# A change to a kernel

A Trainium2 kernel in raw Bass. Each change is traced through the code before it is run; then its result is given, and at the end why.

## The inputs

From the reference program:

~~~python
D_MODEL = 2048
BATCH = 1
SEQ = 256
DEPTH = 1
N_META = 16
CONV_W = D_MODEL // 2
N_CONV_GROUPS = 16
CONV_K = 3
RWKV_W = D_MODEL // 2
HEAD_N = 64
N_RWKV_HEADS = RWKV_W // HEAD_N
DECAY_LORA = 96
AAA_LORA = 96
GATE_LORA = 256
D_FF = 5632
FFN_K = 3
RMS_EPS = 1e-6
GN_EPS = 64e-5
DECAY_SCALE = math.exp(-0.5)
CONV_COLS = 3 * CONV_W
RWKV_COLS = 3 * RWKV_W + DECAY_LORA + AAA_LORA + GATE_LORA
IN_COLS = CONV_COLS + RWKV_COLS
N_MIXERS = 4
HEAD_DIM = 64
N_HEADS = D_MODEL // HEAD_DIM
N_KV_HEADS = N_HEADS // 4
GQA_GROUP = N_HEADS // N_KV_HEADS
WINDOW = 128
Q_BLOCK = 128
DIFF_HEADS = D_MODEL // (2 * HEAD_DIM)
DIFF_V_DIM = 2 * HEAD_DIM
HGRN_HEAD_DIM = 128
HGRN_HEADS = D_MODEL // HGRN_HEAD_DIM
HGRN_CHUNK = 64
IDX_HEADS = 16
IDX_DIM = 64
TOPK_MAX = 256
CONV_WIDTH = 3
NUM_BUCKETS = 32
MAX_DISTANCE = 128
N_SWA = len(range(0, DEPTH, N_MIXERS))
N_DIFF = len(range(1, DEPTH, N_MIXERS))
N_HGRN = len(range(2, DEPTH, N_MIXERS))
SWA_IN = sum(SWA_SPLITS)
def setup_inputs(seed=0):
    out = dict(first_inputs(seed))
    for name, value in second_inputs(seed + 1).items():
        if name != "x":
            out[name + "_2"] = value
    return out
def setup_inputs(seed=0):
    import zlib
    import numpy as np
    out = dict(_drawn_inputs(seed))
    spreads = {}
    factors = {'w_decay_up': 8.0, 'k_k': 7.489, 'ln_x_b': 3.223, 'swa_sinks_2': 5.346}
    for name, (base, spread) in spreads.items():
        noise = np.random.default_rng([zlib.crc32(name.encode()), seed]).standard_normal(out[name].shape)
        drawn = base * np.exp(spread * noise) if base else spread * noise
        out[name] = __import__('jax').numpy.asarray(drawn.astype(out[name].dtype))
    for name, factor in factors.items():
        out[name] = (out[name] * factor).astype(out[name].dtype)
    return out
~~~

## The kernel

This version passes the check below. Parts that the changes do not touch are left out, as marked.

~~~python
import math
from contextlib import ExitStack
import numpy as np
import concourse.bass as bass
from concourse import mybir
F32 = mybir.dt.float32
F32R = mybir.dt.float32r
ALU = mybir.AluOpType
ACT = mybir.ActivationFunctionType
P = 128
D = 2048
KT = D // P
SEQ = 256
N_META = 16
L = SEQ + N_META
# ... lines 16 to 18 left out
RT = RW // P
HEAD = 64
# ... lines 21 to 49 left out
C = 64
CHUNK_LENGTHS = [64, 64, 64, 64, 16]
LEVELS = [6, 6, 6, 6, 4]
SLOTS_OF = [["gram", "turn"] + [part + str(l) for l in range(1, LEVELS[c]) for part in "PJ"] + ["update", "output"]
# ... lines 54 to 81 left out
for _ab in WEAVE:
    _parts = []
    for _k in _ab:
        _parts.append(range(_n, _n + _k))
        _n += _k
    WEAVE_FILL.append(_parts)
    WEAVE_USED.append([[WEAVE_FIRST + x // 2 for x in part if x % 2] for part in _parts])
# ... lines 89 to 100 left out
def program(nc, d):
    with ExitStack() as ctx:
        def sem(name):
            return ctx.enter_context(nc.semaphore(name))
# ... lines 105 to 124 left out
        LENT = base[0] - 4 * L
# ... lines 126 to 144 left out
        pe1 = region("pe1", [P, RT, C + 1], 108032)
        pinv = region("pinv", [P, RT, C], 110112)
        fac = [region("fac0", [P, RT, 2, C], 112160), region("fac1", [P, RT, 2, C], 116256)]
        bk = region("bk", [P, RT, 2, C], 120352)
        lmask = region("lmask", [P, 6, C], 124448)
        gmask = region("gmask", [P, 2, C], 125984)
        identc = region("identc", [P, C], 126496)
# ... lines 152 to 154 left out
        kn = region("kn", [P, RT, L], 8704)
# ... lines 156 to 166 left out
        def chunk_buffer(name):
            t = region(name, [P, RT, C], _o[0])
            _o[0] += 4 * RT * C
            return t
        ga, gak, grb, grk = chunk_buffer("ga"), chunk_buffer("gak"), chunk_buffer("grb"), chunk_buffer("grk")
        am = [chunk_buffer("am0"), chunk_buffer("am1")]
        ub, vb, bt, kt = chunk_buffer("ub"), chunk_buffer("vb"), chunk_buffer("bt"), chunk_buffer("kt")
# ... lines 174 to 178 left out
        tt = at("tt", [P, RT, C], F32, LENT)
        tn = at("tn", [P, RT, C], F32, LENT + 4 * RT * C)
        qb = at("qb", [P, RT, C], F32, LENT + 8 * RT * C)
        zb = at("zb", [P, RT, C], F32, LENT + 12 * RT * C)
        st = region("st", [P, RT, C], 52224)
# ... lines 184 to 187 left out
        ysq = [region("ysq", [P, RT, C], 95200)] * 3 + [kt, bt]
# ... lines 189 to 203 left out
        bias = region("bias", [P, N_HEADS, SEQ], 80896)
        yy = region("yy", [P, KT, 2, SEQ], 113664, F32R)
        y2h, y2l = yy[:, :, 0], yy[:, :, 1]
        SINKW = 2 * (QB + 1) + QB
        sc = region("sc", [P, 2, 2, SINKW], 146432)
        pr = region("pr", [P, 2, 2, SINKW], 152608)
        pt = region("pt", [P, 2, 6, QB], 158784)
        _o = [LENT + 16 * L]
        small = []
        for name, shape in (("sinks", [P, N_HEADS]), ("nsinks", [P, N_HEADS]), ("negmax", [P, 2, 2, 2]),
                            ("rowsum", [P, 2, 2, 2]), ("rdenom", [P, 2, 2, 2])):
            small.append(at(name, shape, F32, _o[0]))
            _o[0] += 4 * int(np.prod(shape[1:]))
        sinks, nsinks, negmax, rowsum, rdenom = small
        mix2 = region("mix2", [P, KT, SEQ], 52224)
        ps = ctx.enter_context(nc.psum_tensor("ps", [P, 8, 512], F32))
        landed = [sem(f"landed{i}") for i in range(RING)]
        high_ready, low_ready, chunk_used = sem("high_ready"), sem("low_ready"), sem("chunk_used")
        vec_landed, consts, h_again, lora_landed = sem("vec_landed"), sem("consts"), sem("h_again"), sem("lora_landed")
        h_landed = [sem(f"h_landed{i}") for i in range(8)]
        vec_rest, spare_ready = sem("vec_rest"), sem("spare_ready")
        bias_stored, bias_landed, erow_ready, sinks_landed = (sem("bias_stored"), sem("bias_landed"),
                                                              sem("erow_ready"), sem("sinks_landed"))
        bias_mm = sem("bias_mm")
        x_high, x_low, h_ready = sem("x_high"), sem("x_low"), sem("h_ready")
        sq_ready, sq_added = sem("sq_ready"), sem("sq_added")
        last_sq, gained, eps_ready = sem("last_sq"), sem("gained"), sem("eps_ready")
        column_ready, row_done, row_again = sem("column_ready"), sem("row_done"), sem("row_again")
        tile_done = sem("tile_done")
        ss_done, root_ready, rstd_ready = sem("ss_done"), sem("root_ready"), sem("rstd_ready")
        group_read = sem("group_read")
        cv_ready, sg_ready, av_ready, act_high, act_low = (sem("cv_ready"), sem("sg_ready"), sem("av_ready"),
                                                           sem("act_high"), sem("act_low"))
        dve_step, z_edge_zero = sem("dve_step"), sem("z_edge_zero")
        yv_ready, y_high, y_low = sem("yv_ready"), sem("y_high"), sem("y_low")
        z_ready = sem("z_ready")
        stored, second_ready = sem("stored"), sem("second_ready")
        pre_act, pre_dve, pre_pe = sem("pre_act"), sem("pre_dve"), sem("pre_pe")
        exp_ready, fac_ready, bk_ready, zeroed = sem("exp_ready"), sem("fac_ready"), sem("bk_ready"), sem("zeroed")
        gram_done, k_masked, b_masked = sem("gram_done"), sem("k_masked"), sem("b_masked")
        k_turned, am_turned, vb_turned, b_turned = (sem("k_turned"), sem("am_turned"), sem("vb_turned"),
                                                    sem("b_turned"))
        kt_ready, vb_ready, bt_ready, tn_ready, tt_ready = (sem("kt_ready"), sem("vb_ready"), sem("bt_ready"),
                                                            sem("tn_ready"), sem("tt_ready"))
        am_ready, q_done, q_ready, dn_done, dt_done = (sem("am_ready"), sem("q_done"), sem("q_ready"), sem("dn_done"),
                                                       sem("dt_done"))
        z_done, zb_ready, u_done, u_ready, s_done, st_ready, y_done, y_ready = (
            sem("z_done"), sem("zb_ready"), sem("u_done"), sem("u_ready"), sem("s_done"), sem("st_ready"),
            sem("y_done"), sem("y_ready"))
        keys_ready, bonus_keys_ready, bonus_done, bonus_ready = (sem("keys_ready"), sem("bonus_keys_ready"),
                                                                 sem("bonus_done"), sem("bonus_ready"))
        centered, ysq_ready, spread_done, yroot_ready = (sem("centered"), sem("ysq_ready"), sem("spread_done"),
                                                         sem("yroot_ready"))
        yn_ready, yg_ready, gup_landed, taps_done = sem("yn_ready"), sem("yg_ready"), sem("gup_landed"), sem("taps_done")
        ups_ready = sem("ups_ready")
        v_turned, vt_ready, q_first = sem("v_turned"), sem("vt_ready"), sem("q_first")
        nsinks_ready, sink_ready, s_ready, sc_ready, p_ready, sum_ready, pn_ready = (
            sem("nsinks_ready"), sem("sink_ready"), sem("s_ready"), sem("sc_ready"), sem("p_ready"), sem("sum_ready"),
            sem("pn_ready"))
        p_turned, pt_ready, o_done, o_high, o_low = (sem("p_turned"), sem("pt_ready"), sem("o_done"),
                                                     sem("o_high"), sem("o_low"))
        G0, n = {}, 0
        for name, groups, _ in PROJECTIONS:
            G0[name] = n
            n += groups
        scratch = nc.dram_tensor("bias_rows", [N_HEADS, 384], F32, kind="Internal").ap()
        def vcol(name, i):
            return vec[:, bass.ds(VEC[name] + i, 1)]
        def over(ap, tiles):
            return ap.unsqueeze(1).broadcast_to([ap.shape[0], tiles, ap.shape[1]])
        SUMS = [("w_in", L), ("w_out", LG), ("gate_up", LG), ("down", SEQ),
                ("in2", SEQ), ("out2", SEQ), ("up2", SEQ), ("down2", SEQ)]
        SUM = {name: s for s, (name, _) in enumerate(SUMS)}
        TOKENS = dict(SUMS)
        OUTPUTS = ("w_out", "down", "out2", "down2")
        POST_GAIN = {"w_out": "g_post_mix", "down": "g_post_ffn", "out2": "norm1", "down2": "norm3"}
        WIDE = ("down", "out2", "down2")
# ... lines 281 to 295 left out
        N_RC = len(CHUNK_LENGTHS)
        T0 = [sum(CHUNK_LENGTHS[:c]) for c in range(N_RC)]
        LAST = N_RC - 1
        TA = T0[LAST - 1]
        TILE_HALF = [slice(0, 4), slice(4, 8)]
        def level(c, l):
            return sum(LEVELS[:c]) + l + 1
        def inner(c, l):
            return sum(LEVELS[:c]) - c + l
        def turned_level(c, l):
            return sum(LEVELS[:c]) - c + l + 1
        def not_last(c, l):
            return sum(LEVELS[:c]) - 2 * c + l
        def bank(b):
            return ps[:, b, :].rearrange("p (f t) -> p f t", f=RT)
        def grams(b):
            return ps[:, b:b + 2, :].rearrange("p b (f x t) -> p (b f) x t", f=4, x=2)
        HEAD_ROWS = [slice(0, HEAD), slice(HEAD, P)]
        block = ctx.enter_context(nc.Block())
        @block.sync
        def _(sp):
            def tiles_in(j):
                sp.dma_start(h[:, 2 * j:2 * j + 2, :], d["ht"][:, 2 * j:2 * j + 2, :]).then_inc(h_landed[j], 16)
            constants = [(ones, "ones", consts), (table, "table", consts), (onehot, "onehot", consts),
                         (maskrow, "maskrow", consts), (ident, "ident", consts), (bones, "bones", consts),
                         (aup, "aup", lora_landed), (wdu, "wdu", lora_landed), (reset, "reset", lora_landed),
                         (lmask, "lmask", lora_landed), (gmask, "gmask", lora_landed), (identc, "identc", lora_landed),
# ... lines 323 to 357 left out
        def _(pool):
# ... lines 359 to 365 left out
            for s, (name, n) in enumerate(SUMS):
# ... lines 367 to 391 left out
                for c, m in enumerate(CHUNK_LENGTHS):
# ... lines 393 to 395 left out
                    if c:
                        pool.wait_ge(b_turned, c)
                    if m < C:
                        pool.memset(bk[:], 0.0).then_inc(zeroed, 1)
                        pool.wait_ge(zeroed, 1)
                    pool.tensor_tensor(bk[:, :, 0, 0:m], b_[:, :, t0:t0 + m], pinv[:, :, 0:m], ALU.mult).then_inc(bk_ready, 1)
                    pool.wait_ge(bk_ready, 2 * c + 1)
                    pool.tensor_tensor(bk[:, :, 1, 0:m], z[:, 4:12, 1 + t0:1 + t0 + m], pinv[:, :, 0:m],
# ... lines 404 to 406 left out
        def _(act):
            def high(n, slot):
# ... lines 409 to 415 left out
                act.activation(wh[:, slot], raw[:, slot], ACT.Copy).then_inc(high_ready, 1)
# ... lines 417 to 427 left out
            def take_root(name):
                act.wait_ge(ss_done, SUM[name] + 1)
                if name in OUTPUTS:
# ... lines 431 to 437 left out
                    act.activation(rstd_post[:, 0:n], ps[:, 2, 0:n], ACT.Copy).then_inc(rstd_ready, 1)
# ... lines 439 to 442 left out
            def x_tile(name, k, t0, gain):
                n = TOKENS[name]
                act.activation(x_halves(name)[0][:, k, 0:n], h[:, k, t0:t0 + n], ACT.Copy, scale=vcol(gain, k)).then_inc(x_high, 1)
# ... lines 446 to 468 left out
            def mix_group(name, g, src, n):
# ... lines 470 to 481 left out
                if name in WIDE:
                    b = 4 * (g % 2)
                    act.wait_ge(chunk_used, FIRST[name] + (g + 1) * CHUNKS[name])
                    act.activation(second[:], ps[:, b:b + 4, SEQ:2 * SEQ], ACT.Copy).then_inc(second_ready, 1)
# ... lines 486 to 489 left out
                for k in range(4 * g, 4 * g + 4):
                    act.activation(src[:, k, :], src[:, k, :], ACT.Copy, scale=vcol(POST_GAIN[name], k)).then_inc(gained, 1)
            def kept(name):
                return min(FIRST[name] + 4 * CHUNKS[name] + RING - 1, N_CHUNKS)
            def plain(name, evacuate, skipped=0, stops={}, ahead=0, late=0):
                first, per = FIRST[name], CHUNKS[name]
                for g in range(skipped, GROUPS[name]):
# ... lines 497 to 505 left out
                    head = min(count, 1)
                    highs(start, head, start % RING)
                    if g and g - 1 not in stops:
                        evacuate(g - 1)
                    if count - head > 8:
                        more(start + head, count - head)
                    else:
                        highs(start + head, count - head, (start + head) % RING)
# ... lines 514 to 535 left out
            act.wait_ge(z_ready, 1)
# ... lines 537 to 561 left out
            act.activation(rkr[:], kn[:], ACT.Square).then_inc(pre_act, 1)
# ... lines 563 to 579 left out
            def refill(s):
                g = ENDED.get(s - 2)
                if g in (9, 12):
                    half = (g - 9) // 3
                    act.wait_ge(yv_ready, half + 1)
                    act.activation(ych[:, TILE_HALF[half]], bg[:], ACT.Copy).then_inc(y_high, 1)
                for n in USED[s]:
                    high(n + RING, n % RING)
            def squares_of_y(c):
                n, t0, b = CHUNK_LENGTHS[c], T0[c], bank(7)
                act.wait_ge(centered, c + 1)
                act.activation(ysq[c][:, :, 0:n], b[:, :, 0:n], ACT.Square)
                act.activation(kn[:, :, t0:t0 + n], b[:, :, 0:n], ACT.Copy).then_inc(ysq_ready, 1)
            def spread_of_y(c):
                n = CHUNK_LENGTHS[c]
                act.wait_ge(spread_done, c + 1)
                act.activation(ysq[c][:, :, 0:n], bank(7)[:, :, 0:n], ACT.Sqrt, scale=1.0 / HEAD,
                               bias=gn_eps[:, 0:1]).then_inc(yroot_ready, 1)
            def gates(half):
                act.wait_ge(pre_pe, 7 + half)
                act.wait_ge(bk_ready, 2 * N_RC)
                act.activation(gate[:, TILE_HALF[half]], ps[:, 0:4, 0:LG], ACT.Copy)
                for f in range(4 * half, 4 * half + 4):
                    last = act.activation(gatew[:, f], ps[:, f % 4, 0:LG], ACT.Copy, scale=vcol("ln_w", f))
                last.then_inc(pre_act, 1)
            for c in range(N_RC):
                n, t0 = CHUNK_LENGTHS[c], T0[c]
                refill(SLOT[c, "gram"])
                if c < LAST:
                    act.wait_ge(k_turned, c + 1)
                    act.activation(kt[:], bank(6), ACT.Copy).then_inc(kt_ready, 1)
                act.wait_ge(vb_turned, c + 1)
                act.activation(vb[:], bank(4), ACT.Copy).then_inc(vb_ready, 1)
                if c < LAST:
                    act.wait_ge(b_turned, c + 1)
                    act.activation(bt[:], bank(5), ACT.Copy).then_inc(bt_ready, 1)
                refill(SLOT[c, "turn"])
                for l in range(1, LEVELS[c]):
                    act.wait_ge(q_done, inner(c, l))
                    act.activation(qb[:], bank(4), ACT.Copy).then_inc(q_ready, 1)
                    if l == 1:
                        act.wait_ge(z_done, c + 1)
                        act.activation(zb[:], bank(7), ACT.Copy).then_inc(zb_ready, 1)
                    if l == 2 and c:
                        squares_of_y(c - 1)
                    if l == 3 and c:
                        spread_of_y(c - 1)
                    if l == 2 and c < LAST:
                        decays(c + 1)
                    if c == LAST and l >= 2:
                        gates(l - 2)
                    refill(SLOT[c, f"P{l}"])
                    refill(SLOT[c, f"J{l}"])
                act.wait_ge(u_done, c + 1)
# ... lines 634 to 640 stand in the diff
                    act.dma_start(gup[:], d["gup"]).then_inc(gup_landed, 16)
            act.wait_ge(yg_ready, 1)
            act.activation(yrh[:, :, 0:TA - TG], yg[:, :, 0:TA - TG], ACT.Copy).then_inc(y_high, 1)
            squares_of_y(LAST)
            refill(SLOT[LAST, "center"])
            spread_of_y(LAST)
            refill(SLOT[LAST, "var"])
            act.wait_ge(yg_ready, 2)
            act.activation(yrh[:, :, TA - TG:LG], yg[:, :, TA - TG:LG], ACT.Copy).then_inc(y_high, 1)
            act.dma_start(h[:], d["ht"]).then_inc(h_again, 16)
            plain("w_out", lambda g: mix_group("w_out", g, mix, LG), ahead=4, late=4)
            take_root("w_out")
            def residual_tile(name, k, t0, gain, base):
                act.wait_ge(h_ready, base + k + 1)
                x_tile(name, k, t0, gain)
            def feed_forward(name, block2):
                first = FIRST[name]
                P0 = PAIRS if block2 else 0
                def gated(p):
                    if not (isinstance(p, int) and p + P0 == 0):
                        act.wait_ge(av_ready, p + P0)
                    act.wait_ge(cv_ready, p + P0 + 1)
                    act.activation(sg[:], cv[:], ACT.Silu).then_inc(sg_ready, 1)
                def activated(p):
                    act.wait_ge(av_ready, p + P0 + 1)
                    act.activation(acth[:, bass.ds(p * 4, 4), :], av[:], ACT.Copy).then_inc(act_high, 1)
                def low_halves(p, half):
                    act.wait_ge(chunk_used, p * 16 + (first + 8 + 8 * half))
                    act.wait_ge(group_read, p * 2 + (G0[name] + half - 1))
                    act.wait_ge(rstd_ready, SUM[name] + 1)
                    act.activation(ups[half][:], ps[:, 4 * half:4 * half + 4, SEQ:2 * SEQ], ACT.Copy).then_inc(ups_ready, 1)
                def pair(p):
                    if block2:
                        highs(p * 16 + (first + 12), 1)
                        low_halves(p, 0)
                        highs(p * 16 + (first + 13), 2, 1)
# ... lines 677 to 705 left out
            act.activation(vt[:], ps[:, 6:8, :], ACT.Copy).then_inc(vt_ready, 1)
# ... lines 707 to 719 left out
            def turn_out(i):
# ... lines 721 to 723 left out
                act.activation(pt[:, i % 2].rearrange("p t q -> p (t q)"),
                               ps[:, 6:8, :].rearrange("p b n -> p (b n)")[:, 0:6 * QB], ACT.Copy).then_inc(pt_ready, 1)
            def out_high(i):
                act.wait_ge(o_done, i + 1)
                act.activation(y2h[:, i], ps[:, 7, SEQ:2 * SEQ], ACT.Copy).then_inc(o_high, 1)
# ... lines 729 to 749 left out
        def _(dve):
# ... lines 751 to 801 left out
            def plain(name, evacuate, skipped=0, stops={}, middles={}, ahead=0, late=0):
                first, per = FIRST[name], CHUNKS[name]
                for g in range(skipped, GROUPS[name]):
# ... lines 805 to 812 left out
                    head = min(count, 1)
                    lows(start, head, start % RING)
                    if g and g - 1 not in stops:
                        evacuate(g - 1)
                    if count - head > 8:
                        more(start + head, count - head)
                    elif g in middles:
                        lows(start + head, 3, (start + head) % RING)
                        middles[g]()
                        lows(start + head + 3, count - head - 3, (start + head + 3) % RING)
                    else:
                        lows(start + head, count - head, (start + head) % RING)
# ... lines 825 to 853 left out
            def z_shift(g):
                dve.wait_ge(group_read, g + 1)
                if g:
                    dve.wait_ge(z_ready, g)
# ... lines 858 to 863 left out
                last.then_inc(z_ready, 1)
            def keys():
                dve.wait_ge(z_ready, 3)
                for f in range(RT):
                    last = dve.tensor_scalar(kn[:, f], z[:, 4 + f, 1:L + 1], vcol("k_k", f), None, ALU.mult)
# ... lines 869 to 886 left out
            def inverse_lengths(c, half):
                n, t0 = CHUNK_LENGTHS[c], T0[c]
                part = rkr[:, TILE_HALF[half], t0:t0 + n]
                dve.wait_ge(pre_act, 9)
                dve.tensor_scalar(part, part, 1e-12, None, ALU.max).then_inc(dve_step, 1)
                dve.wait_ge(dve_step, steps.add())
                dve.reciprocal(part, part).then_inc(dve_step, 1)
                steps.add()
            def unit_keys(c):
                n, t0 = CHUNK_LENGTHS[c], T0[c]
                dve.wait_ge(dve_step, steps.n)
                dve.scalar_tensor_tensor(kn[:, :, t0:t0 + n], kn[:, :, t0:t0 + n], -1.0, rkr[:, :, t0:t0 + n], ALU.mult,
                                         ALU.mult).then_inc(dve_step, 1)
                dve.wait_ge(dve_step, steps.add())
                dve.scalar_tensor_tensor(b_[:, :, t0:t0 + n], kn[:, :, t0:t0 + n], -1.0, b_[:, :, t0:t0 + n], ALU.mult,
                                         ALU.mult).then_inc(keys_ready, 1)
            def factors(c):
# ... lines 904 to 907 left out
                if n < C:
                    dve.memset(dst[:, :, :, n:C], 0.0)
                dve.tensor_copy(pend[:, c], pe1[:, :, n])
                dve.tensor_tensor(dst[:, :, 0, 0:n], kn[:, :, t0:t0 + n], pe1[:, :, 0:n], ALU.mult)
# ... lines 912 to 954 left out
            def conv_read(s):
# ... lines 956 to 958 left out
                half, part = divmod(g - 7, 3)
                dve.wait_ge(chunk_used, 8 * (g + 1))
                if part == 2:
# ... lines 962 to 965 left out
                else:
                    if half:
                        dve.wait_ge(taps_done, half)
                    dve.tensor_tensor((hg if part else cg)[:], ps[:, 0:4, 0:LG + 2], over(rstd[:, TG - 2:L], 4),
                                      ALU.mult).then_inc(group_read, 1)
            def conv_rest(s):
                for age in range(4):
# ... lines 973 to 975 left out
                    half, part = divmod(g - 7, 3)
                    if part == 1 and age == 0:
# ... lines 978 to 980 left out
                    elif part == 1 and age == 1:
# ... lines 982 to 986 left out
                    elif part == 1:
# ... lines 988 to 998 left out
                    elif part == 2 and age == 0:
# ... lines 1000 to 1002 left out
                    elif part == 2 and age == 2:
# ... lines 1004 to 1012 left out
            def level_matrix(c, l):
                if l == 2:
                    dve.wait_ge(tt_ready, level(c, 0))
                dve.tensor_tensor(am[l % 2][:], ga[:], over(lmask[:, l], RT), ALU.mult).then_inc(am_ready, 1)
            def bonus_keys(c):
                now = slice(1 + T0[c], 1 + T0[c] + CHUNK_LENGTHS[c])
                zr = z[:, 12:20, now]
# ... lines 1020 to 1022 left out
                dve.tensor_tensor(zr, zr, z[:, 4:12, now], ALU.mult).then_inc(bonus_keys_ready, 1)
            def bonuses(c, b):
                n, now = CHUNK_LENGTHS[c], slice(1 + T0[c], 1 + T0[c] + CHUNK_LENGTHS[c])
                dve.wait_ge(bonus_done, c + 1)
                dve.tensor_tensor(z[:, 20:28, now], z[:, 20:28, now], bank(b)[:, :, 0:n], ALU.mult).then_inc(bonus_ready, 1)
            def inverse_spread(c, half):
                part = ysq[c][:, TILE_HALF[half], 0:CHUNK_LENGTHS[c]]
                dve.wait_ge(yroot_ready, c + 1)
                dve.reciprocal(part, part).then_inc(dve_step, 1)
                steps.add()
            def unit_y(c):
                n, t0 = CHUNK_LENGTHS[c], T0[c]
                dve.wait_ge(dve_step, steps.n)
                dve.tensor_tensor(kn[:, :, t0:t0 + n], kn[:, :, t0:t0 + n], ysq[c][:, :, 0:n], ALU.mult).then_inc(yn_ready, 1)
# ... lines 1037 to 1044 left out
            def gated(t0, t1, units):
                out = yg[:, :, t0 - TG:t1 - TG]
                dve.wait_ge(yn_ready, units)
                dve.tensor_tensor(out, kn[:, :, t0:t1], gatew[:, :, t0 - TG:t1 - TG], ALU.mult).then_inc(dve_step, 1)
                dve.wait_ge(dve_step, steps.add())
                dve.tensor_tensor(out, out, z[:, 20:28, 1 + t0:1 + t1], ALU.add).then_inc(yg_ready, 1)
            for c in range(N_RC):
# ... lines 1052 to 1056 left out
                dve.tensor_tensor(gak[:], grams(6)[:, :, 0], over(gmask[:, 0], RT), ALU.mult)
                dve.tensor_tensor(grk[:], grams(6)[:, :, 1], over(gmask[:, 1], RT), ALU.mult).then_inc(k_masked, 1)
                dve.wait_ge(gram_done, 2 * c + 2)
                dve.tensor_tensor(am[0][:], grams(4)[:, :, 0], over(lmask[:, 0], RT), ALU.mult).then_inc(am_ready, 1)
                dve.tensor_copy(ga[:], grams(4)[:, :, 0]).then_inc(dve_step, 1)
                ga_step = steps.add()
                dve.tensor_tensor(grb[:], grams(4)[:, :, 1], over(gmask[:, 1], RT), ALU.mult).then_inc(b_masked, 1)
                if c == 0:
                    z_shift(6)
                dve.wait_ge(am_ready, level(c, 0))
                dve.tensor_tensor(tt[:], am[0][:], over(identc[:], RT), ALU.add).then_inc(tt_ready, 1)
# ... lines 1068 to 1072 left out
                dve.wait_ge(am_turned, c + 1)
                dve.tensor_tensor(tn[:], bank(7), over(identc[:], RT), ALU.add).then_inc(tn_ready, 1)
                if c:
                    bonus_keys(c - 1)
                if c == LAST:
                    bonus_keys(c)
                refill(s)
                for l in range(1, LEVELS[c]):
# ... lines 1081 to 1084 left out
                    if l == 3 and c < LAST:
# ... lines 1086 to 1097 left out
                    if l < LEVELS[c] - 1:
                        dve.wait_ge(dn_done, not_last(c, l))
                        dve.wait_ge(tn_ready, turned_level(c, l - 1))
                        dve.tensor_tensor(tn[:], tn[:], bank(5), ALU.add).then_inc(tn_ready, 1)
                    dve.wait_ge(dt_done, inner(c, l))
                    dve.wait_ge(tt_ready, level(c, l - 1))
                    dve.tensor_tensor(tt[:], tt[:], bank(6), ALU.add).then_inc(tt_ready, 1)
                    if c and l == 3:
                        inverse_spread(c - 1, 0)
                    if 0 < c < LAST and l == 4:
# ... lines 1108 to 1113 left out
                if c == LAST:
# ... lines 1115 to 1121 left out
                if c < LAST:
                    dve.wait_ge(s_done, c + 1)
                    ends = pend[:, c].unsqueeze(2).broadcast_to([P, RT, C])
                    if c:
                        dve.wait_ge(st_ready, c)
                        dve.tensor_tensor(st[:], st[:], bank(5), ALU.add).then_inc(dve_step, 1)
                        dve.wait_ge(dve_step, steps.add())
                    dve.tensor_tensor(st[:], st[:] if c else bank(5), ends, ALU.mult).then_inc(st_ready, 1)
                else:
                    gated_bonus(TG, TA, LAST - 1)
                    gated(TG, TA, LAST - 1)
                refill(s)
            s = SLOT[LAST, "center"]
# ... lines 1135 to 1139 left out
            s = SLOT[LAST, "var"]
            gated_bonus(TA, L, N_RC)
            refill(s)
            inverse_spread(LAST, 0)
            inverse_spread(LAST, 1)
            unit_y(LAST)
# ... lines 1146 to 1310 left out
            def head(i, e):
                return 4 * (2 * (i // 4) + e) + i % 4
            def scores(i):
# ... lines 1314 to 1317 left out
                for e in range(2):
                    rev = bias[:, head(i, e), ::-1]
                    sink = nsinks[:, head(i, e):head(i, e) + 1]
# ... lines 1321 to 1375 left out
        def _(pe):
# ... lines 1377 to 1401 left out
            def chunks_of(name, n0, slot0, parity, moving, n, rows, before=None):
                per = CHUNKS[name]
                for c in rows:
                    pe.wait_ge(low_ready, n0 + (c - rows[0] + 1))
                    slot = (slot0 + c - rows[0]) % RING
# ... lines 1407 to 1482 left out
            def per_tile(b, half, lhs, rhs, n, parts=1):
                for i in range(4):
                    f = 4 * half + i
                    for k in range(parts):
                        last = pe.matmul(ps[:, b + i, 0:n], lhs(f, k), rhs(f, k), start=(k == 0), stop=(k == parts - 1))
                last.then_inc(pre_pe, 1)
            def head_lengths(half):
                for i in range(4):
                    for rows in HEAD_ROWS:
                        last = pe.matmul(ps[rows, 4 + i, 0:L], bones[rows, rows], rkr[rows, 4 * half + i, :], start=True, stop=True)
# ... lines 1493 to 1504 left out
            pe.wait_ge(z_ready, 1)
# ... lines 1506 to 1530 left out
            pe.wait_ge(group_read, 5)
            group("w_in", 6, 0, x_of(L), L)
            def x_conv(k):
                return xh[:, k, TG - 2:L], xl[:, k, TG - 2:L]
            def y_of(k):
                if k < RT:
                    return ych[:, k, :], ycl[:, k, :]
                return yrh[:, k - RT, :], yrl[:, k - RT, :]
            def fill(s):
                for x in FILL[s]:
                    n, kk = FIRST_FILL + x // 2, x % 2
                    if x < 96:
                        g, k = 7 + x // 16, x % 16
                        if k == 0:
                            pe.wait_ge(group_read, g)
                        (hi, lo), width = x_conv(k), LG + 2
                    else:
                        k = x - 96
                        if k == 0:
                            pe.wait_ge(pre_act, 11)
                            pe.wait_ge(y_low, 2)
                        (hi, lo), width = y_of(k), LG
                    if kk == 0:
                        pe.wait_ge(low_ready, n + 1)
                    for m in range(4):
                        out = ps[:, m, 0:width]
                        w_high, w_low = wh[:, n % RING, kk, m * P:(m + 1) * P], wl[:, n % RING, kk, m * P:(m + 1) * P]
                        pe.matmul(out, w_high, hi, start=(k == 0), stop=False)
                        pe.matmul(out, w_high, lo, start=False, stop=False)
                        last = pe.matmul(out, w_low, hi, start=False, stop=(x < 96 and k == KT - 1))
                    if kk:
                        last.then_inc(chunk_used, 1)
            def heads(b, terms, done, n=C, rows=C):
                for f in range(RT):
                    for x, (lhs, rhs) in enumerate(terms):
                        for e in range(2):
# ... lines 1567 to 1572 stand in the diff
                heads(4, [(lambda f: am[l % 2][:, f], lambda f: tn[:, f])], q_done)
            def join(c, l):
                pe.wait_ge(q_ready, inner(c, l))
                pe.wait_ge(tt_ready, level(c, l - 1))
                if l < LEVELS[c] - 1:
                    heads(5, [(lambda f: tt[:, f], lambda f: qb[:, f])], dn_done)
                heads(6, [(lambda f: qb[:, f], lambda f: tt[:, f])], dt_done)
            def over_heads(b, lhs, rhs, c, done):
                n = CHUNK_LENGTHS[c]
                for f in range(RT):
                    for rows in HEAD_ROWS:
                        last = pe.matmul(ps[rows, b, C * f:C * f + n], lhs[rows, rows], rhs(f)[rows], start=True, stop=True)
                last.then_inc(done, 1)
            def centers(c):
                pe.wait_ge(y_ready, c + 1)
                over_heads(7, center, lambda f: kn[:, f, T0[c]:T0[c] + CHUNK_LENGTHS[c]], c, centered)
            def spreads(c):
                pe.wait_ge(ysq_ready, c + 1)
                over_heads(7, bones, lambda f: ysq[c][:, f, 0:CHUNK_LENGTHS[c]], c, spread_done)
            def bonus_sums(c, b):
                pe.wait_ge(bonus_keys_ready, c + 1)
                over_heads(b, bones, lambda f: z[:, 12 + f, 1 + T0[c]:1 + T0[c] + CHUNK_LENGTHS[c]], c, bonus_done)
            def gates(half):
                pe.wait_ge(gup_landed, 16)
                if half:
                    pe.wait_ge(pre_act, 10)
                else:
                    pe.wait_ge(group_read, 13)
                per_tile(0, half, lambda f, k: gup[:, k, f * P:(f + 1) * P],
                         lambda f, k: z[:, 2 + k, 1 + TG:1 + L], LG, 2)
            def finish(c, name):
                if c and name == "J1":
                    pe.wait_ge(zb_ready, c + 1)
                    centers(c - 1)
                if c and name == "J2":
                    spreads(c - 1)
                if c and name == ("J4" if c < LAST else "J3"):
                    pe.wait_ge(yroot_ready, c)
                    bonus_sums(c - 1, 7)
                    if c == LAST:
                        bonus_sums(c, 5)
                if c == LAST and name in ("P2", "P3"):
                    gates(("P2", "P3").index(name))
                fill(SLOT[c, name])
            for c in range(N_RC):
                n, t0 = CHUNK_LENGTHS[c], T0[c]
                now = fac[c % 2]
                pe.wait_ge(fac_ready, c + 1)
                pe.wait_ge(bk_ready, 2 * c + 2)
                if c:
                    pe.wait_ge(tt_ready, level(c - 1, LEVELS[c - 1] - 1))
                    pe.wait_ge(u_ready, c)
                else:
                    pe.wait_ge(group_read, 6)
                for part in (1, 0):
# ... lines 1628 to 1662 stand in the diff
                        pe.wait_ge(bt_ready, c + 1)
                    join(c, l)
                    finish(c, f"J{l}")
                pe.wait_ge(tt_ready, level(c, LEVELS[c] - 1))
                pe.wait_ge(zb_ready, c + 1)
                if c:
                    pe.wait_ge(bonus_ready, c)
# ... lines 1670 to 1681 stand in the diff
            spreads(LAST)
            fill(SLOT[LAST, "var"])
            pe.wait_ge(yroot_ready, N_RC)
            pe.wait_ge(bonus_ready, N_RC)
            chunks_of("w_out", FIRST["w_out"] + 4, 0, 1, y_of, LG, range(0, 4))
            pe.wait_ge(y_low, 4)
            chunks_of("w_out", FIRST["w_out"] + 8, 0, 0, y_of, LG, range(4, 8))
            chunks_of("w_out", FIRST["w_out"] + 12, 0, 1, y_of, LG, range(4, 8))
            pe.wait_ge(group_read, G0["w_out"] + 1)
            group("w_out", 2, 0, y_of, LG)
            last_group("w_out", y_of, LG)
            square_sum("w_out")
            def feed_forward(name):
                n = TOKENS[name]
                r0 = G0[name]
                high, low = x_halves(name)
                def x_gate(k):
                    return high[:, k, 0:n], low[:, k, 0:n]
                def x_up(k):
                    return high[:, k, n - SEQ:n], low[:, k, n - SEQ:n]
                def x_both(k):
                    return x2[:, k], None
                open_two(name, (x_gate, x_up), (n, SEQ))
                first, second = (x_both, x_both) if name == "up2" else (x_gate, x_up)
                with pe.Fori(1, PAIRS) as p:
                    pe.wait_ge(group_read, 2 * p + (r0 - 1))
                    group(name, 2 * p, 0, first, n)
                    pe.wait_ge(group_read, 2 * p + r0)
                    group(name, 2 * p + 1, 1, second, SEQ)
            def down(name, p0):
                whole(name, lambda k: (act2[:, k], None), lambda k: (act2[:, k, 0], act2[:, k, 1]), SEQ,
                      lambda k: pe.wait_ge(act_low, p0 + k // 4 + 1))
            feed_forward("gate_up")
            down("down", 0)
            open_two("in2", (x_of(SEQ), x_of(SEQ)), (SEQ, SEQ))
            def in2_piece(g, c0, c1):
# ... lines 1718 to 1726 left out
            def fill_attention(part):
                for x in part:
# ... lines 1729 to 1752 left out
            def scores(i):
# ... lines 1754 to 1760 left out
                for b, (q0, cols) in enumerate(((0, slice(0, QB)), (QB, slice(QB, 384)))):
                    for e in range(2):
                        rows = HEAD_ROWS[e]
                        last = pe.matmul(ps[:, 4 + e, cols], qf[rows, i, q0:q0 + QB], kf[rows, g2, 0:QB + q0], start=True, stop=True)
# ... lines 1765 to 1777 left out
            def values(i):
                g2 = i // 4
                pe.wait_ge(pt_ready, i + 1)
                for b, terms in enumerate((((0, 0),), ((0, 1), (1, 2)))):
                    for x, (kb, t) in enumerate(terms):
                        for e in range(2):
                            last = pe.matmul(ps[HEAD_ROWS[e], 7, SEQ + QB * b:SEQ + QB * (b + 1)],
                                             vt[:, kb, P * g2 + 64 * e:P * g2 + 64 * e + 64], pt[:, i % 2, 3 * e + t, :],
                                             start=(x == 0), stop=(x == len(terms) - 1))
# ... lines 1787 to 1812 left out
def _chunks(w):
    rows, cols = w.shape
    w = w.reshape(rows // 256, 2, P, cols // 512, 512)
# ... lines 1816 to 1823 left out
def _constants():
    i = np.arange(P)
    same_head = (i[:, None] // C == i[None, :] // C).astype(np.float32)
    src, dst = i[:, None] % C, i[None, :] % C
    lsrc, ldst = i[:, None] % C, np.arange(C)[None, :]
    lmask = np.stack([(lsrc // (2 * m) == ldst // (2 * m)) * (lsrc % (2 * m) < m) * (ldst % (2 * m) >= m)
                      for m in (1, 2, 4, 8, 16, 32)], axis=1)
    t = np.arange(C)[None, :]
    gmask = np.stack([(i[:, None] % C) < t, (i[:, None] % C) <= t], axis=1)
    identc = lsrc == ldst
    center = np.eye(P) - same_head / HEAD
    reset = np.ones((P, L))
    reset[:, 0:L:C] = 0.0
# ... lines 1837 to 1843 left out
    return {"ident": np.eye(P), "ones": np.ones((P, P)), "bones": same_head, "lmask": lmask, "gmask": gmask,
            "identc": identc, "center": center, "reset": reset, "onehot": onehot, "maskrow": maskrow}
_OUT = (P, KT, SEQ)
def kernel(**inputs):
# ... lines 1848 to 1854 left out
    columns = _lora_parts(rwkv[:, 3 * RW:], 1) + [rwkv[:, order]]
# ... lines 1856 to 1861 left out
    heads = a["swa_w_in_2"][0][:, :D].reshape(D, 4, 2, 4, HEAD).transpose(0, 1, 3, 2, 4).reshape(D, D)
    in2 = np.concatenate([a["swa_w_in_2"][0][:, D:], heads], axis=1)
# ... lines 1864 to 1892 left out
~~~

## The check

Each version is built for the chip and then run in the instruction-level simulator with its race detector on. The run must end, and the outputs must be finite and agree with the reference within bounds. A version can fail by a data race, a semaphore race, a deadlock, NaN or inf, wrong values, a read of memory that it has not written, or a refusal by the build. The simulator fills memory that was never written with NaN and refuses most reads of bytes that still belong to an earlier tile. The race detector takes semaphore waits and drains, with what follows from them, as order. Queue order serves between TensorE's matmuls and transposes, except in the row-tile case below; on another engine it does not order a compute instruction's write after an earlier compute instruction's read, whatever the distance. It also counts as data races, when nothing orders them, two engines on one PSUM bank and 32-partition quadrant, reads included; two matmuls from different row tiles of one tiling mode into one bank and quadrant; and two Pool instructions in which different Q7 cores both read or both write the same 16 partitions, the cores being counted from each operand's start partition. A wait on an engine's compute instruction covers its earlier compute instructions. Most reads of SBUF or PSUM bytes last written under another tensor's name are refused, padding included.

## Change 1, to the kernel above

~~~diff
--- before.py
+++ after.py
@@ -634,7 +634,11 @@
                 act.activation(ub[:], bank(7), ACT.Copy).then_inc(u_ready, 1)
                 refill(SLOT[c, "update"])
                 act.wait_ge(y_done, c + 1)
-                act.activation(kn[:, :, t0:t0 + n], bank(4)[:, :, 0:n], ACT.Copy).then_inc(y_ready, 1)
+                if c < LAST:
+                    act.activation(kn[:, :, t0:t0 + n], bank(4)[:, :, 0:n], ACT.Copy).then_inc(y_ready, 1)
+                else:
+                    act.activation(kn[:, 0:4, t0:t0 + n], bank(4)[:, 0:4, 0:n], ACT.Copy)
+                    act.activation(kn[:, 4:8, t0:t0 + n], bank(5)[:, 4:8, 0:n], ACT.Copy).then_inc(y_ready, 1)
                 refill(SLOT[c, "output"])
                 if c == LAST - 1:
                     act.wait_ge(taps_done, 2)
@@ -1567,6 +1571,12 @@
                             last = pe.matmul(ps[64 * e:64 * e + rows, b, C * f:C * f + n], lhs(f)[HEAD_ROWS[e]],
                                              rhs(f)[HEAD_ROWS[e]], start=(x == 0), stop=(x == len(terms) - 1))
                 last.then_inc(done, 1)
+            def head(b, f, lhs, rhs, crossed=False, start=True, stop=True, n=C, rows=C):
+                for e in range(2):
+                    o = 64 * (1 - e if crossed else e)
+                    last = pe.matmul(ps[o:o + rows, b, C * f:C * f + n], lhs[HEAD_ROWS[e]], rhs[HEAD_ROWS[e]], start=start,
+                                     stop=stop)
+                return last
             def product(c, l):
                 pe.wait_ge(am_ready, level(c, l))
                 pe.wait_ge(tn_ready, turned_level(c, l - 1))
@@ -1628,35 +1638,66 @@
                     if c and part == 0:
                         pe.wait_ge(y_ready, c)
                         pe.wait_ge(st_ready, c)
-                    for f in range(RT):
+                    for f in (0, 4, 1, 5, 2, 6, 3, 7):
                         for e in range(2):
-                            last = pe.matmul(ps[HEAD_ROWS[e], 4 + 2 * part + f // 4, P * (f % 4):P * (f % 4 + 1)],
+                            rows = HEAD_ROWS[1 - e if f >= 4 else e]
+                            last = pe.matmul(ps[rows, 4 + 2 * part + f // 4, P * (f % 4):P * (f % 4 + 1)],
                                              bk[HEAD_ROWS[e], f, part], now[HEAD_ROWS[e], f].rearrange("p x t -> p (x t)"),
                                              start=True, stop=True)
                     last.then_inc(gram_done, 1)
                 finish(c, "gram")
                 pe.wait_ge(k_masked, c + 1)
+                pe.wait_ge(b_masked, c + 1)
+                def turn_k(f):
+                    return head(6, f, bk[:, f, 1], identc, f >= 4)
+                def turn_b(f):
+                    return head(5, f, bk[:, f, 0], identc, f >= 4)
+                def turn_v(f):
+                    return head(4, f, z[:, 20 + f, 1 + t0:1 + t0 + n], identc, f >= 4, rows=n)
                 if c < LAST:
-                    heads(6, [(lambda f: bk[:, f, 1], lambda f: identc[:])], k_turned)
+                    for f in range(4):
+                        turn_k(f)
+                        turn_b(4 + f)
+                    turn_k(4)
+                    turn_k(5)
+                    turn_b(0)
+                    turn_k(6)
+                    turn_b(1)
+                    turn_k(7).then_inc(k_turned, 1)
+                    turn_b(2)
+                    turn_b(3).then_inc(b_turned, 1)
                 pe.wait_ge(am_ready, level(c, 0))
-                heads(7, [(lambda f: am[0][:, f], lambda f: identc[:])], am_turned)
-                pe.wait_ge(b_masked, c + 1)
-                if c == 0:
-                    heads(5, [(lambda f: bk[:, f, 0], lambda f: identc[:])], b_turned)
-                    pe.wait_ge(z_ready, 7)
-                heads(4, [(lambda f: z[:, 20 + f, 1 + t0:1 + t0 + n], lambda f: identc[:])], vb_turned, rows=n)
-                if 0 < c < LAST:
-                    heads(5, [(lambda f: bk[:, f, 0], lambda f: identc[:])], b_turned)
+                pe.wait_ge(z_ready, 7)
+                for f in range(4):
+                    head(7, f, am[0][:, f], identc)
+                    turn_v(4 + f)
+                for f in range(4, RT):
+                    last = head(7, f, am[0][:, f], identc)
+                last.then_inc(am_turned, 1)
+                for f in range(4):
+                    last = turn_v(f)
+                last.then_inc(vb_turned, 1)
                 finish(c, "turn")
                 for l in range(1, LEVELS[c]):
                     if l == 1:
                         pe.wait_ge(vb_ready, c + 1)
-                    product(c, l)
-                    if l == 1:
-                        terms = [(lambda f: gak[:, f], lambda f: vb[:, f])]
-                        if c:
-                            terms.append((lambda f: now[:, f, 0], lambda f: st[:, f]))
-                        heads(7, terms, z_done)
+                    if l == 1 and c:
+                        pe.wait_ge(am_ready, level(c, l))
+                        pe.wait_ge(tn_ready, turned_level(c, l - 1))
+                        for f in range(RT):
+                            last = head(4, f, am[l % 2][:, f], tn[:, f])
+                            if f < 4:
+                                head(7, 4 + f, now[:, 4 + f, 0], st[:, 4 + f], True, start=(f == 0), stop=False)
+                        last.then_inc(q_done, 1)
+                        for f in range(RT):
+                            if f < 4:
+                                head(7, f, now[:, f, 0], st[:, f], start=False, stop=False)
+                            last = head(7, f, gak[:, f], vb[:, f], start=False)
+                        last.then_inc(z_done, 1)
+                    else:
+                        product(c, l)
+                        if l == 1:
+                            heads(7, [(lambda f: gak[:, f], lambda f: vb[:, f])], z_done)
                     finish(c, f"P{l}")
                     if l == 1 and c < LAST:
                         pe.wait_ge(kt_ready, c + 1)
@@ -1670,12 +1711,44 @@
                 heads(7, [(lambda f: tt[:, f], lambda f: zb[:, f])], u_done)
                 finish(c, "update")
                 pe.wait_ge(u_ready, c + 1)
-                terms = [(lambda f: vb[:, f], lambda f: grk[:, f, 0:n]), (lambda f: ub[:, f], lambda f: grb[:, f, 0:n])]
-                if c:
-                    terms.insert(0, (lambda f: st[:, f], lambda f: now[:, f, 1, 0:n]))
-                heads(4, terms, y_done, n=n)
-                if c < LAST:
-                    heads(5, [(lambda f: kt[:, f], lambda f: vb[:, f]), (lambda f: bt[:, f], lambda f: ub[:, f])], s_done)
+                def out_state(b, f, start):
+                    head(b, f, st[:, f], now[:, f, 1, 0:n], start=start, stop=False, n=n)
+                def out_chunk(b, f, part, start=False):
+                    lhs, rhs = ((vb, grk), (ub, grb))[part]
+                    return head(b, f, lhs[:, f], rhs[:, f, 0:n], f >= 4, start=start, stop=(part == 1), n=n)
+                def next_state(f, part, start=False):
+                    lhs, rhs = ((kt, vb), (bt, ub))[part]
+                    return head(5, f, lhs[:, f], rhs[:, f], f >= 4, start=start, stop=(part == 1))
+                if c == LAST:
+                    for f in range(4, RT):
+                        out_state(5, f, f == 4)
+                    for f in range(4):
+                        out_state(4, f, f == 0)
+                    for f in range(4):
+                        for part in range(2):
+                            out_chunk(4, f, part)
+                    for f in range(4, RT):
+                        for part in range(2):
+                            last = out_chunk(5, f, part)
+                    last.then_inc(y_done, 1)
+                else:
+                    if c:
+                        for f in range(RT):
+                            out_state(4, f, f == 0)
+                    for f in range(4):
+                        for part in range(2):
+                            out_chunk(4, f, part, start=(c == 0 and f == 0 and part == 0))
+                            next_state(4 + f, part, start=(f == 0 and part == 0))
+                    out_chunk(4, 4, 0)
+                    out_chunk(4, 4, 1)
+                    for f in range(4):
+                        for part in range(2):
+                            last = next_state(f, part)
+                            if f < 3:
+                                y_last = out_chunk(4, 5 + f, part)
+                        if f == 2:
+                            y_last.then_inc(y_done, 1)
+                    last.then_inc(s_done, 1)
                 finish(c, "output")
             centers(LAST)
             fill(SLOT[LAST, "center"])
~~~

### Trace

1. The hunks in order:
 - ACT, last chunk: `kn` is now filled from bank 4 (f 0-3) and bank 5 (f 4-7), with one `y_ready` increment.
 - PE helper `head`: one f, two K=64 matmuls. `crossed` sends SBUF rows 0-63 to PSUM partitions 64-127 and rows 64-127 to partitions 0-63.
 - Grams: f order 0,4,1,5,...; f>=4 is crossed. Banks 4 and 5 for part 0, banks 6 and 7 for part 1.
 - Turns: K into bank 6, B into bank 5, am into bank 7, V into bank 4. K, B and V are crossed for f>=4. The `b_masked` and `z_ready` waits move.
 - Level 1, c>0: q in bank 4, z in bank 7, state terms of f 4-7 crossed.
 - Output and state: banks 4 and 5, crossed and uncrossed parts. The last chunk puts its output in both banks.

2. Grams. The bank is `4 + 2 * part + f // 4`. For part 1, f 0-3 go to bank 6 uncrossed and f 4-7 to bank 7 crossed. For part 0 the banks are 4 and 5. Within one bank every matmul has the same crossing, so partitions 0-63 receive from one row tile only (rows 0-63 in banks 4 and 6, rows 64-127 in banks 5 and 7). No bank mixes row tiles in this hunk.

3. Layout. Is the swapped half of f>=4 used consistently? After the grams, `ga`, `gak`, `grb`, `grk` hold head e of f>=4 in half 1-e. The crossed turns place `kt`, `bt`, `vb` in the same swapped half. `product` and `join` keep a half where it is. z: `now` and `st` are unswapped and are multiplied crossed; `gak` with `vb` runs uncrossed, so both terms land in the swapped half. `out_chunk` and `next_state` cross f>=4 back, and `out_state` is uncrossed from unswapped data. `kn` and `st` end up unswapped. The values are consistent.

4. Flags. z for c>0: the first write to bank 7 is f=4 crossed with `start=(f == 0)`. Its e=0 and e=1 cover partitions 64-127 and 0-63, so all quadrants have their bits cleared. The Trainium skill's PSUM page says a later matmul without `first_mm` overwrites where the bit is clear and adds where it is set. Each column block then gets one overwrite followed by additions. Output at c=1: `out_state(4, 0, True)` clears bank 4 and `next_state(4, 0, start=True)` clears bank 5. At c=0 `out_chunk(4, 0, 0, start=True)` does it for bank 4. At c=4 f=4 starts bank 5 and f=0 starts bank 4. Every start comes before the other writes of its bank.

5. Semaphores. Can `b_masked` before the K turn hang? DVE increments it after `gram_done` 2c+2, which PE raises earlier. At c=0, `z_shift(6)` follows `b_masked` on DVE with no printed wait for `k_turned` or `am_turned`; it waits for `group_read` 7, whose producer is in left-out lines. The old code also waited for `z_ready` 7 before `vb_turned`. On the printed waits no cycle forms. `k_turned`, `b_turned`, `am_turned`, `vb_turned`, `q_done`, `z_done`, `y_done` and `s_done` are each incremented once per applicable chunk. `y_last` is set at f=2, part 1, by `out_chunk(4, 7, 1)`, the last output write. Pool overwrites `bk` after `b_turned`, and `turn_b(3)` is later than all `turn_k`.

6. Reads before overwrite. The K turn writes bank 6 after `k_masked`. The B turn writes bank 5 and the V turn bank 4 after `b_masked`, whose DVE increment follows `am_ready` and the `ga` copy. The am turn overwrites bank 7 after `k_masked`. These waits protect the gram reads.

7. Operands. K is 64 rows starting at 0 or 64, and the output starts at 0 or 64, so each instruction has a legal row and column position. `turn_v` with n=16 has 16 lhs columns and 16 output rows. `identc[HEAD_ROWS[e]]` is 64 by 64. No size mismatch appears.

8. Do different row tiles meet in one bank and quadrant? Take c=0, the turns:
 - `turn_k(3)`, uncrossed: e=1 reads rows 64-127 and writes bank 6, partitions 64-127, columns 192-255.
 - `turn_b(7)`: two matmuls into bank 5.
 - `turn_k(4)`, crossed: e=0 reads rows 0-63 and writes bank 6, partitions 64-127, columns 256-319.
 
 Both instructions are 64x64 tiles of one mode, from row tiles 64 and 0, into bank 6, quadrants 2 and 3. The columns are disjoint, but a collision goes by bank and quadrant. Between them stands no `wait_ge` at all; the first increment is on `turn_k(7)`. Likewise `turn_k(3)` e=0 (rows 0-63 to partitions 0-63) meets `turn_k(4)` e=1 (rows 64-127 to partitions 0-63).

9. Does queue order close it? The tensor engine page says matmuls start and complete in program order, yet tiles overlap with starts about 4 ns apart. The PSUM page says two TensorE writes from different row tiles of one mode into one bank and quadrant raise `PSUM_COLLISION`, and software must synchronise them. The check likewise excepts row tiles from queue order. The two matmuls of `turn_b(7)` between them give spacing on the queue, not a semaphore. The old `heads` always sent rows e to half e, and attention `scores` gives each e its own bank (`4 + e`), so the pairing is new here.

10. The same pattern recurs:
 - Bank 5: `turn_b(4..7)` crossed, then `turn_b(0)` uncrossed.
 - Bank 4: `turn_v(4..7)`, then `turn_v(0..3)`, with am turns between and no wait.
 - Bank 7 at c>=1: crossed state terms of f 4-7, then uncrossed `head(7, 0, now...)`, which follows four q products without a wait.
 - Bank 4 at c<4: `out_chunk(4, 3, 1)` uncrossed, then `out_chunk(4, 4, 0)` crossed.
 - Bank 5 at c<4: `next_state(7, 1)` crossed, then `next_state(0, 0)` uncrossed.
 
 Only the last chunk's output separates the crossings by bank in the diff, yet even there `out_state(5, f)` is uncrossed and `out_chunk(5, f)` crossed.

11. Last chunk, bank 5: `bonus_sums(c, 5)` fills it in J3, and PE waits only `bonus_ready` >= 4 before `out_state(5, 4, True)`. Whether DVE's fifth read precedes the `tt_ready` or another waited increment lies in left-out lines (1108 to 1121). It stays open and is not needed.

12. Weighing. Values, flags, operands and semaphore counts hold on the printed lines. The cross-row-tile writes into bank 6 at chunk 0 are met first and are unordered on every schedule. What speaks for a pass is only the deliberate spacing of a few matmuls, which could matter if the detector looked at actual overlap. The forecast is a data race on a PSUM bank between two matmuls of different row tiles.

Verdict before the run: it fails with a data race (chance of passing: 14 in 100).

### Result

The version failed with a data race.

~~~text
PsumBankConflict: PSUM bank conflict (core 0): PE WRITE(ps) and the earlier PE WRITE(ps) both use PSUM bank 6, partitions 64-95, and nothing orders them: the earlier instruction is PE instruction #1470 and engine PE is only synchronized with PE instructions through #1432. PSUM collision: two Tensor Engine matmuls from different row tiles (stationary operands at SBUF partitions 64 and 0, tiling mode 64x64) write the same PSUM bank quadrant (partitions 64-127 and 64-127) without ordering. The PE array runs different row tiles of one tiling mode concurrently; on trn2 this is NRT error 1004 (PSUM_COLLISION) at 4 or more fp32 columns per matmul and silently wrong sums at 1-2 columns.
Prior Instruction I-7362 :  PE Matmult out=[dt.float32@ps_set+265408:[[4096, 64], [1, 64]]] in=[dt.float32@identc_set+4096:[[64, 64], [1, 64]], dt.float32@bk_set+65984:[[1024, 64], [1, 64]]] start_tensor_calc=True stop_tensor_calc=True tile_size=(64, 64) tile_position=(64, 64) 
Current Instruction I-7365 :  PE Matmult out=[dt.float32@ps_set+265472:[[4096, 64], [1, 64]]] in=[dt.float32@identc_set:[[64, 64], [1, 64]], dt.float32@bk_set+576:[[1024, 64], [1, 64]]] start_tensor_calc=True stop_tensor_calc=True tile_size=(64, 64) tile_position=(0, 64) 
  Fi
~~~

## Trying a fix

Step 8 found it: I-7362 (row 64, PE #1470) is `turn_k(3)`, I-7365 (row 0) `turn_k(4)`, both bank 6, synchronization ending at #1432. PE must wait on its own matmuls here and at step 10's places; step 11's possible bank 5 overlap is avoided through bank 6.

~~~diff
--- before.py
+++ after.py
@@ -257,4 +257,5 @@
         yn_ready, yg_ready, gup_landed, taps_done = sem("yn_ready"), sem("yg_ready"), sem("gup_landed"), sem("taps_done")
         ups_ready = sem("ups_ready")
+        tiles_passed = sem("tiles_passed")
         v_turned, vt_ready, q_first = sem("v_turned"), sem("vt_ready"), sem("q_first")
         nsinks_ready, sink_ready, s_ready, sc_ready, p_ready, sum_ready, pn_ready = (
@@ -639,5 +640,5 @@
                 else:
                     act.activation(kn[:, 0:4, t0:t0 + n], bank(4)[:, 0:4, 0:n], ACT.Copy)
-                    act.activation(kn[:, 4:8, t0:t0 + n], bank(5)[:, 4:8, 0:n], ACT.Copy).then_inc(y_ready, 1)
+                    act.activation(kn[:, 4:8, t0:t0 + n], bank(6)[:, 4:8, 0:n], ACT.Copy).then_inc(y_ready, 1)
                 refill(SLOT[c, "output"])
                 if c == LAST - 1:
@@ -1658,5 +1659,7 @@
                     for f in range(4):
                         turn_k(f)
-                        turn_b(4 + f)
+                        last = turn_b(4 + f)
+                    last.then_inc(tiles_passed, 1)
+                    pe.wait_ge(tiles_passed, 2 * c + 1)
                     turn_k(4)
                     turn_k(5)
@@ -1675,4 +1678,5 @@
                     last = head(7, f, am[0][:, f], identc)
                 last.then_inc(am_turned, 1)
+                pe.wait_ge(am_turned, c + 1)
                 for f in range(4):
                     last = turn_v(f)
@@ -1690,4 +1694,5 @@
                                 head(7, 4 + f, now[:, 4 + f, 0], st[:, 4 + f], True, start=(f == 0), stop=False)
                         last.then_inc(q_done, 1)
+                        pe.wait_ge(q_done, inner(c, l))
                         for f in range(RT):
                             if f < 4:
@@ -1722,13 +1727,15 @@
                 if c == LAST:
                     for f in range(4, RT):
-                        out_state(5, f, f == 4)
+                        out_state(6, f, f == 4)
                     for f in range(4):
                         out_state(4, f, f == 0)
                     for f in range(4):
                         for part in range(2):
-                            out_chunk(4, f, part)
+                            last = out_chunk(4, f, part)
+                    last.then_inc(tiles_passed, 1)
+                    pe.wait_ge(tiles_passed, 2 * c + 1)
                     for f in range(4, RT):
                         for part in range(2):
-                            last = out_chunk(5, f, part)
+                            last = out_chunk(6, f, part)
                     last.then_inc(y_done, 1)
                 else:
@@ -1739,5 +1746,7 @@
                         for part in range(2):
                             out_chunk(4, f, part, start=(c == 0 and f == 0 and part == 0))
-                            next_state(4 + f, part, start=(f == 0 and part == 0))
+                            last = next_state(4 + f, part, start=(f == 0 and part == 0))
+                    last.then_inc(tiles_passed, 1)
+                    pe.wait_ge(tiles_passed, 2 * c + 2)
                     out_chunk(4, 4, 0)
                     out_chunk(4, 4, 1)
~~~

Each change of row tile within a bank now follows a wait on a later PE matmul, which covers the earlier ones. `tiles_passed` counts 1 to 8 over chunks 0 to 3 and reaches 9 at the last. Every waited increment stands earlier in the PE queue, so no cycle arises. Bank 6 is free after the last `tt_ready`. The remaining risk is a reader in a left-out line or a further hidden fault; a pass is likely. Chance of passing: 84 in 100.

The patched version stopped with an error in the simulator.

~~~text
RuntimeError: I-7946: start=False matmul into ps outside an open accumulation group in that PSUM bank (none started, already stopped, or the data belongs to another group): missing start=True?
~~~

### A second try, on top of the first

The first fault is gone: the run stops with no bank conflict, on a flag fault that it had hidden. I-7946 is a `start=False` matmul outside an open group; the message names no bank. The instruction count makes chunk 0's output likely: `out_chunk(4, 0, 0)` starts bank 4, `out_chunk(4, 0, 1)` stops it, then `out_chunk(4, 1, 0)` comes with `start=False`. The lines `start=(c == 0 and f == 0 and part == 0)` and `stop=(part == 1)` set it off; step 4 followed only the written bits. `next_state`, the z terms and `out_state` slip alike. Each f needs its own start and stop while `stop=(part == 1)` closes each f, and none may start while another f is open there, since a start clears the bank's bits. For f>=4 state and chunk terms use different row tiles, so each switch waits.

~~~diff
--- before.py
+++ after.py
@@ -1573,4 +1573,9 @@
                                              rhs(f)[HEAD_ROWS[e]], start=(x == 0), stop=(x == len(terms) - 1))
                 last.then_inc(done, 1)
+            passed = []
+            def settle(last):
+                passed.append(last)
+                last.then_inc(tiles_passed, 1)
+                pe.wait_ge(tiles_passed, len(passed))
             def head(b, f, lhs, rhs, crossed=False, start=True, stop=True, n=C, rows=C):
                 for e in range(2):
@@ -1660,6 +1665,5 @@
                         turn_k(f)
                         last = turn_b(4 + f)
-                    last.then_inc(tiles_passed, 1)
-                    pe.wait_ge(tiles_passed, 2 * c + 1)
+                    settle(last)
                     turn_k(4)
                     turn_k(5)
@@ -1689,13 +1693,15 @@
                         pe.wait_ge(am_ready, level(c, l))
                         pe.wait_ge(tn_ready, turned_level(c, l - 1))
-                        for f in range(RT):
+                        for f in range(4):
+                            head(7, 4 + f, now[:, 4 + f, 0], st[:, 4 + f], True, stop=False)
+                            settle(head(4, f, am[l % 2][:, f], tn[:, f]))
+                            last = head(7, 4 + f, gak[:, 4 + f], vb[:, 4 + f], start=False)
+                            if f < 3:
+                                settle(last)
+                        for f in range(4, RT):
                             last = head(4, f, am[l % 2][:, f], tn[:, f])
-                            if f < 4:
-                                head(7, 4 + f, now[:, 4 + f, 0], st[:, 4 + f], True, start=(f == 0), stop=False)
                         last.then_inc(q_done, 1)
-                        pe.wait_ge(q_done, inner(c, l))
-                        for f in range(RT):
-                            if f < 4:
-                                head(7, f, now[:, f, 0], st[:, f], start=False, stop=False)
+                        for f in range(4):
+                            head(7, f, now[:, f, 0], st[:, f], stop=False)
                             last = head(7, f, gak[:, f], vb[:, f], start=False)
                         last.then_inc(z_done, 1)
@@ -1718,5 +1724,5 @@
                 pe.wait_ge(u_ready, c + 1)
                 def out_state(b, f, start):
-                    head(b, f, st[:, f], now[:, f, 1, 0:n], start=start, stop=False, n=n)
+                    return head(b, f, st[:, f], now[:, f, 1, 0:n], start=start, stop=False, n=n)
                 def out_chunk(b, f, part, start=False):
                     lhs, rhs = ((vb, grk), (ub, grb))[part]
@@ -1726,36 +1732,32 @@
                     return head(5, f, lhs[:, f], rhs[:, f], f >= 4, start=start, stop=(part == 1))
                 if c == LAST:
-                    for f in range(4, RT):
-                        out_state(6, f, f == 4)
                     for f in range(4):
-                        out_state(4, f, f == 0)
-                    for f in range(4):
+                        out_state(6, 4 + f, True)
+                        out_state(4, f, True)
                         for part in range(2):
                             last = out_chunk(4, f, part)
-                    last.then_inc(tiles_passed, 1)
-                    pe.wait_ge(tiles_passed, 2 * c + 1)
-                    for f in range(4, RT):
+                        settle(last)
                         for part in range(2):
-                            last = out_chunk(6, f, part)
+                            last = out_chunk(6, 4 + f, part)
+                        if f < 3:
+                            settle(last)
                     last.then_inc(y_done, 1)
                 else:
-                    if c:
-                        for f in range(RT):
-                            out_state(4, f, f == 0)
                     for f in range(4):
+                        if c:
+                            out_state(4, f, True)
                         for part in range(2):
-                            out_chunk(4, f, part, start=(c == 0 and f == 0 and part == 0))
-                            last = next_state(4 + f, part, start=(f == 0 and part == 0))
-                    last.then_inc(tiles_passed, 1)
-                    pe.wait_ge(tiles_passed, 2 * c + 2)
-                    out_chunk(4, 4, 0)
-                    out_chunk(4, 4, 1)
+                            out_chunk(4, f, part, start=(c == 0 and part == 0))
+                            last = next_state(4 + f, part, start=(part == 0))
+                    settle(last)
                     for f in range(4):
+                        if c:
+                            settle(out_state(4, 4 + f, True))
                         for part in range(2):
-                            last = next_state(f, part)
-                            if f < 3:
-                                y_last = out_chunk(4, 5 + f, part)
-                        if f == 2:
-                            y_last.then_inc(y_done, 1)
+                            y_last = out_chunk(4, 4 + f, part, start=(c == 0 and part == 0))
+                            last = next_state(f, part, start=(part == 0))
+                        if c and f < 3:
+                            settle(last)
+                    y_last.then_inc(y_done, 1)
                     last.then_inc(s_done, 1)
                 finish(c, "output")
~~~

Every f now opens and closes its own group before the next one starts in that bank, and `settle` orders each change of row tile by a PE wait on an earlier matmul. No matmul gets two increments, and `tiles_passed` is raised only in front of its wait, so its counts cannot deadlock. The new risk is a group that one row tile opens and another closes, or a further fault in later chunks. A pass remains likely. Chance of passing: 84 in 100.

The patched version passed the check.

The pass confirms both repairs together in the check, no hunk alone; a chip was not tried. After chunk 0, seven `settle` calls break up each z, and seven or eight each output, which is more order than the chip's rule needs. "Each f needs its own start and stop" holds only while `stop=(part == 1)` closes each f: by the PSUM page one start per bank and quadrant can serve all f, whose columns are disjoint, and if only the last of them stops the group, one switch of row tile per bank is enough, as in the first try. The message does not say which of its three reasons held, so the early stop is read from the code. "`settle` orders each change" misses V, ordered by `am_turned`. Placing I-7946 and moving to bank 6 guess at left-out lines.

## Why change 1 failed

The deciding rule is that different row tiles of one tiling mode may not write one bank and quadrant unordered. The message and the PSUM page both state it. Before the change, `heads` sent rows e to half e, so each quadrant of a bank met one row tile there.

The second rule is the simulator's: as its message has it for this kernel's matmuls, a `start=False` matmul needs an accumulation group that is still open. `heads` kept it with `start=(x == 0)` and a stop on the last term of each f. The changed code shared one start among several f but stopped after the first. The PSUM page says `last_mm` has no observable effect on hardware, so the early stop by itself would change nothing there.

A chip can be harmed by the first fault, if the two matmuls overlap in time: the PSUM page measured error 1004 at four or more fp32 columns, and these matmuls write 64. This kernel on a chip: not run.

The trace in hindsight. Steps 8 and 9 decided the first failure, naming the exact pair and the rule. Step 10 is false in "Only the last chunk's output separates the crossings by bank in the diff": the grams do so (banks 4 and 6 uncrossed, 5 and 7 crossed), while the last chunk's output mixes both crossings in bank 5. The further switches listed there are not in the message.

Step 4 followed the written bits and left out the `stop` flags, so step 12 is wrong that the flags hold: the first try's run was refused over a group that was not open. The patched version gives each f its own start, so its pass says nothing about the shared starts of step 4. It keeps the crossed layout, which supports step 3 on values.

Step 5 is false in counting `q_done` once per chunk: it is incremented once per level, as `inner(c, l)` counts it, and the outcome does not turn on it. Step 5 also rested partly on left-out lines for `group_read`. Step 11 did too and stays unsettled, since the patched version writes those outputs to bank 6 instead.

To carry over. When a change gives PE matmuls that use part of the array's rows other partitions, another bank or another order, list for each PSUM bank and quadrant which row tile each matmul uses. Wherever the row tile switches there within one tiling mode, require a wait on PE, directly or through another engine's waits, or an explicit drain on PE; other matmuls in between give no order in the check. For the simulator, check in the same list that every `start=False` matmul falls between a start and the stop of its group.
